# A change to a kernel

A Trainium2 kernel in raw Bass. Each change is traced through the code before it is run; then its result is given, and at the end why.

## The inputs

From the reference program:

~~~python
D_MODEL = 1024
BATCH = 1
SEQ = 512
DEPTH = 2
DEC_BATCH = 8
DEC_SEQ = 16
PAST_LEN = 256
CHUNK = 64
Q_BLOCK = 128
D_PLE = 256
N_HEADS_A = 8
QK_NOPE = 64
QK_ROPE = 32
V_HEAD = 64
KV_LORA = 128
Q_LORA = 256
WIDTH_A = N_HEADS_A * V_HEAD
CONV_CH = D_MODEL // 2
CONV_W = 31
CONV_STATE = CONV_W - 1
D_MIX = WIDTH_A + CONV_CH
D_IN = Q_LORA + KV_LORA + QK_ROPE + WIDTH_A + 2 * CONV_CH + CONV_CH
ROPE_THETA = 10000.0
ATTN_SCALE = (QK_NOPE + QK_ROPE) ** -0.5
EPS = 1e-6
NEG_INF = -1e30
kernel_name = "hymba_mla_conformer_stream_step"
_drawn_inputs = setup_inputs
def setup_inputs(seed: int = 0) -> dict:
    key = jax.random.key(seed)
    ks = jax.random.split(key, 24)
    f32 = jnp.float32
    def nrm(k, shape, scale=1.0):
        return jax.random.normal(k, shape, f32) * scale
    def gain(k, shape):
        return 1.0 + 0.05 * jax.random.normal(k, shape, f32)
    return {
        'x_prompt': nrm(ks[0], (BATCH, SEQ, D_MODEL)),
        'x_sample': nrm(ks[1], (DEC_BATCH, DEC_SEQ, D_MODEL)),
        'cache_ckv': nrm(ks[2], (DEPTH, DEC_BATCH, PAST_LEN, KV_LORA)),
        'cache_krope': nrm(ks[3], (DEPTH, DEC_BATCH, PAST_LEN, QK_ROPE)),
        'state_conv': nrm(ks[4], (DEPTH, DEC_BATCH, CONV_STATE, CONV_CH), 0.5),
        'p_prompt': nrm(ks[5], (DEPTH, BATCH, SEQ, D_PLE)),
        'p_sample': nrm(ks[6], (DEPTH, DEC_BATCH, DEC_SEQ, D_PLE)),
        'ln_in': gain(ks[7], (DEPTH, D_MODEL)),
        'w_in': nrm(ks[8], (DEPTH, D_MODEL, D_IN), D_MODEL ** -0.5),
        'ln_q': gain(ks[9], (DEPTH, Q_LORA)),
        'w_q_b': nrm(ks[10], (DEPTH, Q_LORA, N_HEADS_A * (QK_NOPE + QK_ROPE)), Q_LORA ** -0.5),
        'ln_kv': gain(ks[11], (DEPTH, KV_LORA)),
        'w_kv_b': nrm(ks[12], (DEPTH, KV_LORA, N_HEADS_A * (QK_NOPE + V_HEAD)), KV_LORA ** -0.5),
        'conv_w': nrm(ks[13], (DEPTH, CONV_W, CONV_CH), CONV_W ** -0.5),
        'conv_b': nrm(ks[14], (DEPTH, CONV_CH), 0.01),
        'ln_conv_g': gain(ks[15], (DEPTH, CONV_CH)),
        'ln_conv_b': nrm(ks[16], (DEPTH, CONV_CH), 0.01),
        'ln_out_a': gain(ks[17], (DEPTH, WIDTH_A)),
        'ln_out_c': gain(ks[18], (DEPTH, CONV_CH)),
        'w_out': nrm(ks[19], (DEPTH, D_MIX, D_MODEL), D_MIX ** -0.5),
        'w_pe': nrm(ks[20], (DEPTH, D_PLE, D_MODEL), D_PLE ** -0.5),
        'ln_pg': gain(ks[21], (DEPTH, D_MODEL)),
        'w_pg': nrm(ks[22], (DEPTH, D_MODEL, D_MODEL), D_MODEL ** -0.5),
        'ln_f': gain(ks[23], (D_MODEL,)),
    }
def setup_inputs(seed=0):
    import zlib
    import numpy as np
    out = dict(_drawn_inputs(seed))
    spreads = {}
    factors = {'conv_b': 3.813, 'ln_conv_b': 7.398, 'ln_pg': 5.656}
    for name, (base, spread) in spreads.items():
        noise = np.random.default_rng([zlib.crc32(name.encode()), seed]).standard_normal(out[name].shape)
        drawn = base * np.exp(spread * noise) if base else spread * noise
        out[name] = __import__('jax').numpy.asarray(drawn.astype(out[name].dtype))
    for name, factor in factors.items():
        out[name] = (out[name] * factor).astype(out[name].dtype)
    return out
~~~

## The kernel

This version passes the check below. Parts that the changes do not touch are left out, as marked.

~~~python
from contextlib import ExitStack
import concourse.bass as bass
from concourse import mybir
ALU = mybir.AluOpType
ACT = mybir.ActivationFunctionType
F32 = mybir.dt.float32
F32R = mybir.dt.float32r
I32 = mybir.dt.int32
BF16 = mybir.dt.bfloat16
P = 128
D = 1024
SEQ = 512
DEPTH = 2
NB, NS, PAST = 8, 16, 256
PLE = 256
HEADS, NOPE, ROPE, VH = 8, 64, 32, 64
LORA, QLORA = 128, 256
CH, TAPS = 512, 31
STATE = TAPS - 1
SCALE = float(NOPE + ROPE) ** -0.5
EPS = 1e-6
NEG = -1e30
TILES = SEQ // P + 1
TOK = TILES * P
# ... lines 25 to 30 stand in the diff
BLK = {name: i for i, name in enumerate(BLOCKS)}
ZCOL = {"zA": (0, NZ), "ga": (NZ, 512), "uv": (NZ + 512, 512), "ug": (NZ + 1024, 512), "gc": (NZ + 1536, 512)}
def input_order(block):
    return (2, 3, 0, 1) if block == "o0" else (0, 1, 2, 3)
CHUNKS = [(b, c) for b in BLOCKS for c in ((0,) if b[:2] == "pe" else input_order(b))]
PARTS = [c for c in CHUNKS if c[0][:2] != "pe"]
PART = {c: i for i, c in enumerate(PARTS)}
UNITS = HEADS * (SEQ // P)
QUANTA = [(b, c, t) for b in ("gc", "ga") for c in range(4) for t in range(TILES)]
EARLY = 2 * TILES
FILL = {}
for _q in range(EARLY, len(QUANTA)):
    FILL[_q - EARLY] = _q
# ... lines 44 to 50 stand in the diff
    turn = [0]
    def cyc(*names):
        for n in names:
            order["STO"[turn[0] % 3]].append(n)
            turn[0] += 1
# ... lines 56 to 59 left out
    cyc("uk0", "uk1", "st0", "st1", "p0", "p1", "p2")
    for t in range(TILES):
        cyc(("u", t))
# ... lines 63 to 79 stand in the diff
        if i == 0:
            order["O"].append(("oh", h))
        if i == 1 and h < HEADS - 1:
            order["T"].append(("k", h + 1))
        if i == 2 and h < HEADS - 1:
            order["T"].append(("q", h + 1))
        if 0 <= NB + u - CONV_OUT < TILES:
            order["T"].append(("cv", NB + u - CONV_OUT))
        order["T"].append(("p", NB + u))
# ... lines 89 to 95 left out
def build(nc, a):
    ctx = ExitStack()
    plan = shared_bank_plan()
    with ctx:
        def sb(name, shape, dt=F32):
            return ctx.enter_context(nc.sbuf_tensor(name, shape, dt))
        H = sb("H", [P, TILES, D])
        Y = H
        XHI = sb("XHI", [P, TILES, KT, P], F32R)
        XLO = sb("XLO", [P, TILES, KT, P], F32R)
        WR = sb("WR", [P, RAW, 2, 512])
# ... lines 107 to 109 left out
        PTR = sb("PTR", [P, 2, TOK])
        UT = sb("UT", [P, 4, STATE + SEQ])
        UTS = sb("UTS", [P, 4, NB, STATE + NS])
        VT = sb("VT", [P, 4 * TOK])
        VTv = VT[:, :].rearrange("p (t c e) -> p t c e", c=4, e=P)
        WQ = sb("WQ", [P, 2, HEADS, 128])
        WKV = sb("WKV", [P, HEADS, 128])
        Z = sb("Z", [P, TILES, NZ + ROPE])
        CQT = sb("CQT", [P, 2, TOK])
        CKVT = sb("CKVT", [P, TOK])
        KRS = sb("KRS", [P, P])
        V = sb("V", [P, 4, 512])
        QL = V[:, 0:2, :].rearrange("p a (s h t) -> p (a s) h t", h=HEADS, t=NS)
        OL = sb("OL", [P, HEADS, P])
        UKT = OL
        KH = sb("KH", [P, 2, 512])
        QH = sb("QH", [P, 2, 512])
# ... lines 127 to 146 stand in the diff
        MS = sb("MS", [P, 32])
        RS = sb("RS", [P, 32])
# ... lines 149 to 156 stand in the diff
        BN6 = sb("BN6", [P, TILES, 6])
        MV = sb("MV", [P, TILES, 2])
        G_IN, G_PG, G_OUT, G_Q, G_CB = 0, 8, 16, 24, 26
        acc = [ctx.enter_context(nc.psum_tensor(f"acc{t}", [P, 512], F32)) for t in range(TILES)]
        shared = {b: ctx.enter_context(nc.psum_tensor(f"shared{b}", [P, 512], F32)) for b in "STO"}
        sems = []
        def sem(name):
            s = ctx.enter_context(nc.semaphore(name))
            sems.append(s)
            return s
        filled = {b: sem(f"filled_{b}") for b in "STO"}
        drained = {b: sem(f"drained_{b}") for b in "STO"}
        acc_filled = [sem(f"acc_filled{t}") for t in range(TILES)]
        acc_drained = [sem(f"acc_drained{t}") for t in range(TILES)]
        w_loaded = [sem(f"w_loaded{i}") for i in range(RAW)]
# ... lines 172 to 180 left out
        p_in = sem("p_in")
        wq_in = sem("wq_in")
        wq_rot = sem("wq_rot")
# ... lines 184 to 190 stand in the diff
        latents_ready = sem("latents_ready")
        gated = sem("gated")
        exped = sem("exped")
# ... lines 194 to 209 left out
        const_in = sem("const_in")
        const_set = sem("const_set")
        y_stored = sem("y_stored")
        def bank(name):
            return shared[plan[name][0]]
        def fill_wait(eng, name):
            b, i = plan[name]
            if i:
                eng.wait_ge(drained[b], i)
        def fill_inc(ins, name):
            ins.then_inc(filled[plan[name][0]], 1)
        def filled_wait(eng, name):
            b, i = plan[name]
            eng.wait_ge(filled[b], i + 1)
        def drain_inc(ins, name):
            ins.then_inc(drained[plan[name][0]], 1)
        def copied_wait(eng, name):
            b, i = plan[name]
            eng.wait_ge(drained[b], i + 1)
# ... lines 229 to 235 left out
        def rsqrt(eng, chain, src, dst, n):
            half = NR[:, 0, 0:n]
# ... lines 238 to 249 left out
        def part_used(eng, i):
            name, c = PARTS[i]
            if c == input_order(name)[-1]:
                eng.wait_ge(acc_filled[TILES - 1], BLK[name] + 1)
# ... lines 254 to 261 left out
        def raw_slot(i):
            j = CHUNKS.index(PARTS[i])
            return j, WR[:, j % RAW, :, 0:width(PARTS[i][0])]
        spill = nc.dram_tensor("residual_spill", (P, TILES, D), F32, kind="Internal").ap()
        with nc.Block() as block:
            @block.sync
            def _(sp):
                sp.dma_start(H[:, 0:4, :], a["x_prompt"].rearrange("o (t p) d -> p (o t) d", p=P)).then_inc(const_in, 16)
                sp.dma_start(H[:, 4, :], a["x_sample"].rearrange("b s d -> (b s) d")).then_inc(const_in, 16)
# ... lines 271 to 284 stand in the diff
            with nc.Block() as block:
                @block.sync
                def _(sp):
                    for name, g, n in (("ln_in", G_IN, 8), ("ln_pg", G_PG, 8), ("ln_out_a", G_OUT, 4),
                                       ("ln_out_c", G_OUT + 4, 4), ("ln_q", G_Q, 2), ("conv_b", G_CB, 4)):
                        sp.dma_start(ROWS[g:g + n, :], at(name).rearrange("o (k p) -> (o k) p", p=P)).then_inc(rows_in, 16)
                    def chunk(j):
                        name, c = CHUNKS[j]
                        if j >= RAW:
                            before = CHUNKS[j - RAW]
                            if before in PART:
                                sp.wait_ge(split_ready, PART[before] + 1)
                            else:
                                sp.wait_ge(acc_filled[TILES - 1], BLK[before[0]] + 1)
# ... lines 299 to 302 left out
                        src = at(w)[:, 2 * P * c:2 * P * (c + 1), col:col + n]
                        sp.dma_start(WR[:, j % RAW, :, 0:n],
                                     src.rearrange("o (k p) n -> p (o k) n", p=P)).then_inc(w_loaded[j % RAW], 16)
                    chunk(0)
                    chunk(1)
                    sp.dma_start(VT[0:TAPS, 1024:1536], at("conv_w").rearrange("o k c -> (o k) c")).then_inc(taps_in, 16)
                    sp.dma_start(WKV[:, :, :], at("w_kv_b").rearrange("o r (h e) -> (o r) h e", e=128)).then_inc(wkv_in, 16)
                    sp.dma_start(VT[0:120, 0:1024].rearrange("p (a c) -> p a c", a=2),
                                 at("state_conv").rearrange("o (a b) j c -> (b j) (o a) c", a=2)).then_inc(state_in, 16)
                    sp.dma_start(OTOK[:, 0:4, 0:PLE], at("p_prompt").rearrange("l o (t p) d -> p (l o t) d", p=P)).then_inc(p_in, 16)
                    sp.dma_start(OTOK[:, 4, 0:PLE], at("p_sample").rearrange("o b s d -> (o b s) d")).then_inc(p_in, 16)
                    chunk(2)
                    for k in range(2):
                        sp.dma_start(WQ[:, k, :, 0:NOPE + ROPE],
                                     at("w_q_b")[:, P * k:P * (k + 1), :].rearrange("o p (h e) -> (o p) h e", h=HEADS)).then_inc(wq_in, 16)
                    sp.dma_start(LNKV[:, :], at("ln_kv").to_broadcast([P, LORA])).then_inc(lnkv_in, 16)
                    sp.dma_start(spill, H[:, :, :]).then_inc(spilled, 16)
# ... lines 320 to 322 left out
                    sp.wait_ge(spilled, 16)
                    for t in range(TILES):
                        filled_wait(sp, ("y", t, 0))
                        sp.dma_start(H[:, t, :], spill[:, t, :]).then_inc(h_in, 16)
# ... lines 327 to 329 left out
                def _(pe):
                    mm = nc.tensor.matmul
                    def flip(out, in_):
                        rows = in_.shape[0]
                        return nc.tensor.transpose(out, in_, IDENT[0:rows, 0:rows])
                    def quad(name):
                        return bank(name)[:, :].rearrange("p (j t) -> p j t", t=P)
                    fill_wait(pe, "gain")
                    pe.wait_ge(rows_in, 16 * 6)
                    fill_inc(flip(bank("gain")[:, 0:30], ROWS[:, :]), "gain")
                    fill_wait(pe, "taps")
# ... lines 341 to 344 left out
                    def flip_half(name, src):
                        g = name[2]
                        fill_wait(pe, name)
# ... lines 348 to 377 left out
                    def quantum(name, c, t):
# ... lines 379 to 383 left out
                        if first and BLK[name]:
                            pe.wait_ge(acc_drained[t], BLK[name])
                        for k in range(2):
                            hi, lo = XHI[:, t, 2 * c + k, :], XLO[:, t, 2 * c + k, :]
# ... lines 388 to 392 left out
                        if final:
                            last.then_inc(acc_filled[t], 1)
                        elif t == TILES - 1:
                            last.then_inc(piece_used, 1)
                    for name in ("uv", "ug"):
                        for c in range(4):
                            for t in range(TILES):
                                if name == "uv":
                                    copied_wait(pe, ("x", t, c // 2))
# ... lines 402 to 406 left out
                    for c in range(4):
                        if c == 2:
                            for t in range(TILES):
                                name = ("u", t)
                                fill_wait(pe, name)
# ... lines 412 to 420 left out
                    for t in range(TILES):
                        name = ("small", t)
                        fill_wait(pe, name)
# ... lines 424 to 430 left out
                    for t in range(TILES):
                        copied_wait(pe, ("small", t))
                    for g in range(2):
                        name = f"qs{g}"
                        fill_wait(pe, name)
# ... lines 436 to 440 left out
                    copied_wait(pe, "uk0")
                    copied_wait(pe, "uk1")
                    for g in range(2):
                        name = f"ql{g}"
                        fill_wait(pe, name)
                        copied_wait(pe, f"qs{g}")
                        for j in range(4):
                            last = mm(quad(name)[:, j, :], UKT[0:NOPE, 4 * g + j, :], QS[0:NOPE, :, 4 * g + j, :],
                                      start=True, stop=True)
                        fill_inc(last, name)
# ... lines 451 to 463 stand in the diff
                        fill_wait(pe, name)
                        for j in range(w // P):
                            last = flip(quad(name)[:, j, :], SB[:, n % 2, P * j:P * (j + 1)])
                        fill_inc(last, name)
                    def sample_values(s):
                        name = ("o", s)
                        fill_wait(pe, name)
# ... lines 471 to 482 stand in the diff
                        q_lat = QL[:, s, :, :].rearrange("p h t -> p (h t)")
                        q_rot = QS[NOPE:P, s, :, :].rearrange("p h t -> p (h t)")
                        mm(bank(name)[:, 0:PAST], q_lat, CTK[:, 0:PAST], start=True, stop=False)
                        mm(bank(name)[:, 0:PAST], q_rot, CTK[NOPE:P, PAST:2 * PAST], start=False, stop=True)
                        new = bank(name)[:, PAST:PAST + P]
# ... lines 488 to 510 stand in the diff
                        fill_inc(mm(bank(name)[0:NOPE, :], WKV[:, h, 0:NOPE], CKVT[:, 0:SEQ], start=True, stop=True), name)
                    def queries(h):
                        name = ("q", h)
                        fill_wait(pe, name)
                        for k in range(2):
                            last = mm(bank(name)[:, :], WQ[:, k, h, :], CQT[:, k, 0:SEQ], start=(k == 0), stop=(k == 1))
                        fill_inc(last, name)
                    def scores(u):
                        h, i = divmod(u, 4)
                        name = ("s", NB + u)
                        fill_wait(pe, name)
                        if i == 0:
                            copied_wait(pe, ("k", h))
                            copied_wait(pe, ("q", h))
# ... lines 525 to 527 left out
                    def values(u):
# ... lines 529 to 531 left out
                        if i == 0:
                            fill_wait(pe, name)
                        copied_wait(pe, ("p", n))
                        for j in range(i + 1):
                            last = mm(quad(name)[:, i, :], PT[:, n % 2, j, :], V[:, j, P * (h // 2):P * (h // 2 + 1)],
                                      start=(j == 0), stop=(j == i))
                        if i == 3:
# ... lines 539 to 544 stand in the diff
                    for u in range(UNITS):
                        h, i = divmod(u, 4)
                        if u < UNITS - 1:
                            scores(u + 1)
                        if u:
                            values(u - 1)
                        if i == 1 and h < HEADS - 1:
                            keys(h + 1)
# ... lines 553 to 558 stand in the diff
                            fill_wait(pe, name)
                            pe.wait_ge(conv_done, 8 * TAPS)
                            for c in range(4):
                                last = flip(quad(name)[:, c, :], VTv[:, t, c, :])
                            fill_inc(last, name)
# ... lines 564 to 582 stand in the diff
                    for c in (2, 3):
                        for t in range(TILES):
                            copied_wait(pe, ("y", t, 1))
# ... lines 586 to 589 left out
                    for c in (0, 1):
                        for t in range(TILES):
                            copied_wait(pe, ("y", t, 0))
                            quantum("o0", c, t)
                    def flip_h(t):
                        pe.wait_ge(acc_drained[t], BLK["o1"] + 1)
# ... lines 596 to 604 left out
                    for name in ("pg0", "pg1"):
                        for c in range(4):
                            for t in range(TILES):
                                if name == "pg0":
                                    copied_wait(pe, ("h", t, c // 2))
                                quantum(name, c, t)
                @block.scalar
                def _(act):
# ... lines 613 to 621 left out
                    def copy(out, in_, scale=None):
                        return av(out, in_, ACT.Copy) if scale is None else av(out, in_, ACT.Copy, scale=scale)
                    def quad(name):
                        return bank(name)[:, :].rearrange("p (j t) -> p j t", t=P)
                    def high(i):
                        j, raw = raw_slot(i)
                        act.wait_ge(w_loaded[j % RAW], 16 * (j // RAW + 1))
# ... lines 629 to 633 left out
                    def high_half(name):
                        _, t, g = name
                        filled_wait(act, name)
                        copy(XHI[:, t, 4 * g:4 * g + 4, :], quad(name)).then_inc(half_hi, 1)
                    copied_wait(act, "gain")
# ... lines 639 to 646 left out
                    for g in range(2):
                        name = f"uk{g}"
                        filled_wait(act, name)
                        drain_inc(copy(UKT[0:NOPE, 4 * g:4 * g + 4, :], quad(name)[0:NOPE, :, :]), name)
# ... lines 651 to 658 left out
                    for g in range(3):
# ... lines 660 to 662 left out
                        for k in range(2):
                            src = bank(name)[:, 0:2 * P * m].rearrange("p (t k e) -> p k t e", k=2, e=P)[:, k]
# ... lines 665 to 698 left out
                    for t in range(TILES):
                        name = ("u", t)
                        filled_wait(act, name)
                        if t < TILES - 1:
                            drain_inc(copy(UT[:, :, STATE + P * t:STATE + P * (t + 1)], quad(name)), name)
                        else:
# ... lines 705 to 707 left out
                            drain_inc(last, name)
                    leave(12, latent_out)
                    for t in range(TILES):
                        act.wait_ge(acc_drained[t], BLK["zA"] + 1)
# ... lines 712 to 715 left out
                    for t in range(TILES):
                        copy(Z[:, t, 0:QLORA], Z[:, t, 0:QLORA], RS[:, 5 + t:6 + t]).then_inc(cq_scaled, 1)
                    for t in range(TILES):
                        name = ("small", t)
                        filled_wait(act, name)
# ... lines 721 to 724 left out
                        if t < TILES - 1:
                            copy(KH[NOPE:P, 0, cols], quad(name)[NOPE:P, 3, :])
                            drain_inc(copy(KH[NOPE:P, 1, cols], quad(name)[NOPE:P, 3, :]), name)
                        else:
                            drain_inc(copy(KRS[NOPE:P, :], quad(name)[NOPE:P, 3, :]), name)
                    for g in range(2):
                        name = f"ql{g}"
                        filled_wait(act, name)
                        for j in range(4):
                            last = copy(QL[:, :, 4 * g + j, :], quad(name)[:, j, :].rearrange("p (s t) -> p s t", t=NS))
                        drain_inc(last, name)
                    high(15)
                    def filler_out(n):
# ... lines 738 to 744 left out
                        act.wait_ge(acc_filled[t], BLK[name] + 1)
# ... lines 746 to 750 left out
                    def probs(n, w):
                        copied_wait(act, ("s", n))
                        av(SB[:, n % 2, 0:w], SB[:, n % 2, 0:w], ACT.Exp, scale=-1.0, bias=NBIAS[:, n:n + 1],
                           accum_out=SUMS[:, n:n + 1]).then_inc(exped, 1)
                    def probs_out(n, k):
                        name = ("p", n)
                        filled_wait(act, name)
                        drain_inc(copy(PT[:, n % 2, 0:k, :], quad(name)[:, 0:k, :]), name)
                    def cache_out(s):
                        name = ("c", s)
                        filled_wait(act, name)
                        drain_inc(copy(CTK[:, :], bank(name)[:, :]), name)
                    def sample_out(s):
                        name = ("o", s)
# ... lines 765 to 779 stand in the diff
                        filled_wait(act, name)
# ... lines 781 to 791 stand in the diff
                            keys_out(h + 1)
                        probs(NB + u, P * (i + 1))
                        filler_out(NB + u)
                        t = NB + u - CONV_OUT
                        if 0 <= t < TILES:
                            name = ("cv", t)
                            filled_wait(act, name)
                            drain_inc(copy(VTv[:, t, :, :], quad(name)), name)
# ... lines 800 to 803 left out
                    for t in range(TILES):
# ... lines 805 to 808 left out
                        av(TH[:, k % 2, :], VT[:, 512 * t:512 * (t + 1)], ACT.Tanh, scale=0.5).then_inc(v_tanh, 1)
# ... lines 810 to 814 left out
                    def embedding_out(half):
                        for t in range(TILES):
                            act.wait_ge(acc_filled[t], BLK["pe0"] + half + 1)
                            out = OTOK[:, t, :] if half == 0 else VT[:, 512 * t:512 * (t + 1)]
                            copy(out, acc[t][:, :]).then_inc(acc_drained[t], 1)
# ... lines 820 to 822 left out
                    for t in range(TILES):
                        copy(Y[:, t, 512:1024], Y[:, t, 512:1024], RS[:, 20 + t:21 + t]).then_inc(yc_scaled, 1)
# ... lines 825 to 837 left out
                    for t in range(TILES):
                        act.wait_ge(acc_drained[t], BLK["o1"] + 1)
# ... lines 840 to 843 left out
                    def pg_out(half, t):
                        act.wait_ge(acc_filled[t], BLK["pg0"] + half + 1)
# ... lines 846 to 852 left out
                def _(dve):
                    chain = Chain(dve, dve_chain)
                    tt, stt = nc.vector.tensor_tensor, nc.vector.scalar_tensor_tensor
                    def quad(name):
                        return bank(name)[:, :].rearrange("p (j t) -> p j t", t=P)
                    filled_wait(dve, "gain")
# ... lines 859 to 862 left out
                    def low(i):
                        _, raw = raw_slot(i)
# ... lines 865 to 871 left out
                    def low_half(name):
                        _, t, g = name
# ... lines 874 to 898 left out
                    def tap(k):
                        n = 8 * k
                        for c in range(4):
                            w = CWT[:, c, k:k + 1]
                            bias = GT[:, G_CB + c:G_CB + c + 1]
                            for part in range(2):
                                if part == 0:
                                    out = VTv[:, 0:4, c, :]
                                    src = UT[:, c, k:k + SEQ].rearrange("p (t e) -> p t e", e=P)
                                else:
                                    out = VTv[:, 4, c, :].rearrange("p (b j) -> p b j", b=NB)
                                    src = UTS[:, c, :, k:k + NS]
                                if k == 0:
                                    ins = nc.vector.tensor_scalar(out, src, w, bias, ALU.mult, ALU.add)
                                else:
                                    dve.wait_ge(conv_done, n - 7)
                                    ins = stt(out=out, in0=src, scalar=w, in1=out, op0=ALU.mult, op1=ALU.add)
                                ins.then_inc(conv_done, 1)
                                n += 1
                    low(10)
                    low(11)
                    for t in range(TILES):
                        copied_wait(dve, ("u", t))
# ... lines 922 to 940 left out
                    tt(kr, KRA[:, :, :, :], KRB[:, :, :, :], ALU.add).then_inc(latents_ready, 1)
                    low(14)
                    for g in range(2):
                        name = f"qs{g}"
                        filled_wait(dve, name)
# ... lines 946 to 949 left out
                        drain_inc(last, name)
                    low(15)
                    def mask(n, w, add):
                        name = ("s", n)
                        filled_wait(dve, name)
                        drain_inc(nc.vector.tensor_tensor_reduce(SB[:, n % 2, 0:w], bank(name)[:, 0:w], add, -SCALE, 3e38,
                                                                 ALU.add, ALU.min, NBIAS[:, n:n + 1]), name)
                    def filler_gate(n):
# ... lines 958 to 960 left out
                            return
                        name, c, t = QUANTA[FILL[n]]
                        if c == 3:
# ... lines 964 to 977 stand in the diff
                        filled_wait(dve, name)
                        drain_inc(tt(QH[:, h % 2, :], bank(name)[:, :], ROPET[:, 0:SEQ], ALU.mult), name)
                    def head_out(h):
# ... lines 981 to 984 left out
                        filled_wait(dve, name)
                        own = quad(name)[:, :, VH * (h % 2):VH * (h % 2 + 1)]
                        drain_inc(tt(OTOK[:, 0:4, VH * h:VH * (h + 1)], own,
                                     RSUM[:, n:n + 4].unsqueeze(2).to_broadcast([P, 4, VH]), ALU.mult), name)
                    def normed(t):
                        v = VT[:, 512 * t:512 * (t + 1)]
                        chain.link(nc.vector.tensor_scalar(v, v, MV[:, t, 0:1], RSV[:, t:t + 1], ALU.subtract, ALU.mult))
                        tt(v, v, LCG, ALU.mult).then_inc(ln_scaled, 1)
                    def layer_norm(n):
                        n -= CONV_OUT
                        if 0 <= n < TILES:
                            copied_wait(dve, ("cv", n))
                            nc.vector.bn_stats(BN6[:, n, :], VT[:, 512 * n:512 * (n + 1)]).then_inc(stats_ready, 1)
# ... lines 998 to 1005 left out
                            dve.wait_ge(lnconv_in, 32)
                            for t in range(2):
                                normed(t)
# ... lines 1009 to 1014 stand in the diff
                        if u < UNITS - 1:
                            w = P * ((i + 1) % 4 + 1)
                            mask(NB + u + 1, w, MASK[:, 512 - w:512])
                        if i == 0 and h:
                            head_out(h - 1)
                        if i == 2 and h < HEADS - 1:
                            queries_out(h + 1)
                        for k in TAP[NB + u]:
# ... lines 1023 to 1026 left out
                    copied_wait(dve, ("oh", HEADS - 1))
                    copied_wait(dve, "oa")
# ... lines 1029 to 1052 left out
                    def onto_residual(half, t):
                        dve.wait_ge(acc_filled[t], BLK["o0"] + half + 1)
                        hh = H[:, t, 512 * half:512 * (half + 1)]
                        tt(hh, hh, acc[t][:, :], ALU.add).then_inc(acc_drained[t], 1)
# ... lines 1057 to 1078 left out
                    for half in range(2):
                        for t in range(TILES):
                            emb = OTOK[:, t, :] if half == 0 else VT[:, 512 * t:512 * (t + 1)]
                            gate(emb, emb, acc_drained[t], BLK["pg0"] + half + 1).then_inc(gated, 1)
                            if half == 0 and t == 1:
                                low(33)
                            dve.wait_ge(gated, 21 + 5 * half + t)
                            hh = H[:, t, 512 * half:512 * (half + 1)]
                            stt(out=hh, in0=emb, scalar=0.5, in1=hh, op0=ALU.mult, op1=ALU.add).then_inc(h_done, 1)
                        if half == 0:
                            low(34)
                            low(35)
                @block.gpsimd
# ... lines 1092 to 1104 stand in the diff
                    for name, rows, col, n in (("new_ckv", None, QLORA, LORA), ("new_krope", None, NZ - ROPE, ROPE)):
                        pool.dma_start(at(name + "_prompt").rearrange("l o (t p) r -> p (l o t) r", p=P),
                                       Z[:, 0:4, col:col + n]).then_inc(latents_stored, 16)
                        pool.dma_start(at(name + "_sample").rearrange("o b s r -> (o b s) r"),
                                       Z[:, 4, col:col + n]).then_inc(latents_stored, 16)
                    pool.wait_ge(gated, TILES)
                    pool.dma_start(at("new_conv_prompt").rearrange("l o s c -> (l o s) c"),
                                   Y[P - STATE:P, TILES - 2, 512:1024]).then_inc(u_stored, 16)
# ... lines 1113 to 1120 stand in the diff
                    pool.dma_start(LCB, at("ln_conv_b").to_broadcast([P, CH])).then_inc(lnconv_in, 16)
                    pool.wait_ge(lnconv_in, 32)
                    for t in range(TILES):
                        pool.wait_ge(ln_scaled, t + 1)
                        v = VT[:, 512 * t:512 * (t + 1)]
# ... lines 1126 to 1133 left out
        with nc.Block() as block:
            @block.sync
            def _(sp):
                sp.dma_start(LNF, a["ln_f"].unsqueeze(0).to_broadcast([P, D])).then_inc(const_in, 16)
                for t in range(TILES):
                    sp.wait_ge(h_done, t + 1)
                    dst = a["y_prompt"][0, P * t:P * (t + 1), :] if t < 4 else a["y_sample"].rearrange("b s d -> (b s) d")
                    sp.dma_start(dst, H[:, t, :]).then_inc(y_stored, 16)
                sp.wait_ge(y_stored, 16 * TILES)
            @block.scalar
            def _(act):
# ... lines 1145 to 1150 left out
            def _(dve):
# ... lines 1152 to 1154 left out
                dve.wait_ge(const_in, 16)
# ... lines 1156 to 1166 left out
def constants():
    import numpy as np
    f = np.float32
    half = ROPE // 2
    inv = (f(10000.0) ** (-np.arange(half, dtype=f) / f(half))).astype(f)
    pos = np.concatenate([np.arange(SEQ), np.tile(PAST + np.arange(NS), NB)]).astype(f)
    ang = pos[:, None] * inv[None, :]
    cos, sin = np.cos(ang).astype(f), np.sin(ang).astype(f)
    ropet = np.ones((P, TOK), f)
    ropet[64:80] = cos.T
    ropet[80:96] = cos.T
# ... lines 1178 to 1189 stand in the diff
    from concourse import mybir as _mybir
    from concourse.bass_utils import run_bass_kernel_spmd as _run
    nc = _bacc.Bacc("TRN2", target_bir_lowering=False, num_devices=1)
    given = {name: _np.ascontiguousarray(inputs[name]) for name in _INS}
# ... lines 1194 to 1203 left out
~~~

## The check

Each version is built for the chip and then run in the instruction-level simulator with its race detector on. The run must end, and the outputs must be finite and agree with the reference within bounds. A version can fail by a data race, a semaphore race, a deadlock, NaN or inf, wrong values, a read of memory that it has not written, or a refusal by the build. The simulator fills memory that was never written with NaN and refuses most reads of bytes that still belong to an earlier tile.

## Change 1, to the kernel above

~~~diff
--- before.py
+++ after.py
@@ -25,6 +25,7 @@
 KT = D // P
 RAW = 3
 SPLIT = 2
+CACHED = 4
 NZ = QLORA + LORA + ROPE
 MAGIC = float(0x5F3759DF)
 BLOCKS = ["uv", "ug", "zA", "gc", "ga", "pe0", "pe1", "o0", "o1", "pg0", "pg1"]
@@ -44,7 +45,10 @@
 TAP = {-1: list(range(5))}
 _left = list(range(5, TAPS))
 for _n in range(NB + UNITS):
+    if _n == NB:
+        TAP["turn"] = [_left.pop(0) for _ in range(2)]
     TAP[_n] = [_left.pop(0)] if _left and (_n < NB or _n % 8 != 7) else []
+EMBED = UNITS - 8
 CONV_OUT = NB + 21
 def shared_bank_plan():
     order = {"S": [], "T": [], "O": []}
@@ -63,17 +67,17 @@
     for t in range(TILES):
         cyc(("small", t))
     cyc("qs0", "qs1", "ql0", "ql1")
-    order["T"].append(("c", 0))
+    order["T"] += [("c", 0), ("c", 1)]
     for s in range(NB):
         order["S"].append(("s", s))
         order["O"].append(("o", s))
-        if s < NB - 1:
-            order["T"].append(("c", s + 1))
+        if s < NB - 2:
+            order["T"].append(("c", s + 2))
         order["T"].append(("p", s))
+    order["T"] += [("k", 0), ("q", 0)]
     for j in range(4):
         cyc(("v", j))
     order["S"].append("oa")
-    order["T"] += [("k", 0), ("q", 0)]
     for u in range(UNITS):
         h, i = divmod(u, 4)
         order["S"].append(("s", NB + u))
@@ -127,20 +131,20 @@
         QS = QH[:, :, :].rearrange("p a (s h t) -> p (a s) h t", h=HEADS, t=NS)
         SB = sb("SB", [P, 2, 512])
         PT = sb("PT", [P, 2, 4, P])
-        CKV = sb("CKV", [P, 2, 2, LORA])
-        CKR = sb("CKR", [P, 2, 2, 128])
+        CKV = V[:, 2:4, :].rearrange("p a (b j r) -> p (a b) j r", b=2, r=LORA)
+        CKR = sb("CKR", [P, CACHED, 2, 128])
         CTK = sb("CTK", [P, 512])
         TH = sb("TH", [P, 2, 512])
-        ROWS = sb("ROWS", [30, P])
+        ROWS = VT[0:30, 1536:1536 + P]
         GT = sb("GT", [P, 30])
         CWT = sb("CWT", [P, 4, TAPS])
         LNKV = sb("LNKV", [P, LORA])
-        LCG = CKV[:, :, :, :].rearrange("p a b r -> p (a b r)")
+        LCG = sb("LCG", [P, CH])[:, :]
         LCB = CTK[:, :]
         IDENT = sb("IDENT", [P, P])
         ROPET = sb("ROPET", [P, TOK])
         ROPEK = sb("ROPEK", [P, TILES, 4, 16])
-        MASK = sb("MASK", [P, 512])
+        MASK = sb("MASK", [P, 512], BF16)
         MROW = sb("MROW", [1, 240])
         ONES = sb("ONES", [1, P])
         JUNK = sb("JUNK", [P, D], BF16)
@@ -149,8 +153,8 @@
         HR = sb("HR", [P, 8])
         NR = sb("NR", [P, 3, 16])
         RSV = sb("RSV", [P, TILES])
-        KRA = sb("KRA", [P, TILES, 2, 16])
-        KRB = sb("KRB", [P, TILES, 2, 16])
+        KRA = SB[:, 0, 0:32 * TILES].rearrange("p (t a e) -> p t a e", t=TILES, a=2)
+        KRB = SB[:, 1, 0:32 * TILES].rearrange("p (t a e) -> p t a e", t=TILES, a=2)
         NBIAS = sb("NBIAS", [P, NB + UNITS])
         SUMS = sb("SUMS", [P, NB + UNITS])
         RSUM = sb("RSUM", [P, NB + UNITS])
@@ -184,7 +188,7 @@
         wkv_in = sem("wkv_in")
         lnkv_in = sem("lnkv_in")
         lnconv_in = sem("lnconv_in")
-        cache_in = [sem(f"cache_in{i}") for i in range(2)]
+        cache_in = [sem(f"cache_in{i}") for i in range(CACHED)]
         squares = sem("squares")
         rstd_ready = sem("rstd_ready")
         cq_scaled = sem("cq_scaled")
@@ -271,14 +275,16 @@
                 sp.dma_start(IDENT[:, :], a["c_ident"]).then_inc(const_in, 16)
                 sp.dma_start(ROPET[:, :], a["c_ropet"]).then_inc(const_in, 16)
                 sp.dma_start(ROPEK[:, :, :, :], a["c_ropek"]).then_inc(const_in, 16)
-                sp.dma_start(MASK[:, :], a["c_mask"]).then_inc(const_in, 16)
                 sp.dma_start(MROW[:, :], a["c_mrow"]).then_inc(const_in, 16)
-                sp.wait_ge(const_in, 16 * 7)
+                sp.wait_ge(const_in, 16 * 6)
             @block.gpsimd
             def _(pool):
                 nc.gpsimd.memset(UT[:, :, 0:STATE], 0.0).then_inc(const_set, 1)
                 nc.gpsimd.memset(CKR[:, :, :, 0:NOPE], 0.0).then_inc(const_set, 1)
                 nc.gpsimd.memset(ONES[:, :], 1.0).then_inc(const_set, 1)
+                nc.gpsimd.memset(MASK[:, :], 0.0).then_inc(const_set, 1)
+                pool.wait_ge(const_set, 4)
+                nc.gpsimd.memset(MASK[0:P // 2, 512 - P // 2:512], NEG).then_inc(const_set, 1)
         with nc.Fori(0, DEPTH) as layer:
             def at(name):
                 return a[name][bass.ds(layer, 1)]
@@ -451,13 +457,24 @@
                     def filler(n):
                         if n in FILL:
                             quantum(*QUANTA[FILL[n]])
+                    def embed(half, t):
+                        if t == 0:
+                            j = CHUNKS.index((f"pe{half}", 0))
+                            pe.wait_ge(w_loaded[j % RAW], 16 * (j // RAW + 1))
+                        pe.wait_ge(acc_drained[t], BLK["pe0"] + half)
+                        slot = CHUNKS.index((f"pe{half}", 0)) % RAW
+                        for k in range(2):
+                            last = mm(acc[t][:, :], PTR[:, k, P * t:P * (t + 1)], WR[:, slot, k, :],
+                                      start=(k == 0), stop=(k == 1))
+                        last.then_inc(acc_filled[t], 1)
                     def flip_cache(s):
                         name = ("c", s)
                         fill_wait(pe, name)
-                        pe.wait_ge(cache_in[s % 2], 48 * (s // 2 + 1))
+                        slot = s % CACHED
+                        pe.wait_ge(cache_in[slot], 48 * (s // CACHED + 1))
                         for j in range(2):
-                            flip(quad(name)[:, j, :], CKV[:, s % 2, j, :])
-                            last = flip(quad(name)[:, 2 + j, :], CKR[:, s % 2, j, :])
+                            flip(quad(name)[:, j, :], CKV[:, slot, j, :])
+                            last = flip(quad(name)[:, 2 + j, :], CKR[:, slot, j, :])
                         fill_inc(last, name)
                     def flip_probs(n, w):
                         name = ("p", n)
@@ -471,12 +488,10 @@
                         copied_wait(pe, ("p", s))
                         out = bank(name)[:, 0:P]
                         for j in range(2):
-                            mm(out, CKV[:, s % 2, j, :], PT[:, s % 2, j, :], start=(j == 0), stop=False)
+                            mm(out, CKV[:, s % CACHED, j, :], PT[:, s % 2, j, :], start=(j == 0), stop=False)
                         fill_inc(mm(out, Z[:, TILES - 1, QLORA:QLORA + LORA], PT[:, s % 2, 2, :],
                                     start=False, stop=True), name)
-                    copied_wait(pe, "ql1")
-                    flip_cache(0)
-                    for s in range(NB):
+                    def sample_scores(s):
                         name = ("s", s)
                         fill_wait(pe, name)
                         copied_wait(pe, ("c", s))
@@ -488,23 +503,20 @@
                         mm(new, q_lat, CKVT[:, SEQ:TOK], start=True, stop=False)
                         mm(new, q_rot, KRS[NOPE:P, :], start=False, stop=False)
                         fill_inc(mm(new, ONES[:, :], MROW[:, 112 - NS * s:240 - NS * s], start=False, stop=True), name)
+                    copied_wait(pe, "ql1")
+                    flip_cache(0)
+                    sample_scores(0)
+                    flip_cache(1)
+                    for s in range(NB):
+                        if s < NB - 1:
+                            sample_scores(s + 1)
                         if s:
                             sample_values(s - 1)
-                        if s < NB - 1:
-                            flip_cache(s + 1)
+                        if s < NB - 2:
+                            flip_cache(s + 2)
                         filler(s)
                         pe.wait_ge(p_scaled, s + 1)
                         flip_probs(s, PAST + P)
-                    sample_values(NB - 1)
-                    for j in range(4):
-                        name = ("v", j)
-                        fill_wait(pe, name)
-                        fill_inc(mm(bank(name)[:, :], CKVT[:, P * j:P * (j + 1)], WKV[:, :, NOPE:P], start=True, stop=True), name)
-                    fill_wait(pe, "oa")
-                    copied_wait(pe, ("o", NB - 1))
-                    for h in range(HEADS):
-                        last = mm(bank("oa")[:, VH * h:VH * (h + 1)], OL[:, h, :], WKV[:, h, NOPE:P], start=True, stop=True)
-                    fill_inc(last, "oa")
                     def keys(h):
                         name = ("k", h)
                         fill_wait(pe, name)
@@ -539,6 +551,16 @@
                             fill_inc(last, name)
                     keys(0)
                     queries(0)
+                    sample_values(NB - 1)
+                    for j in range(4):
+                        name = ("v", j)
+                        fill_wait(pe, name)
+                        fill_inc(mm(bank(name)[:, :], CKVT[:, P * j:P * (j + 1)], WKV[:, :, NOPE:P], start=True, stop=True), name)
+                    fill_wait(pe, "oa")
+                    copied_wait(pe, ("o", NB - 1))
+                    for h in range(HEADS):
+                        last = mm(bank("oa")[:, VH * h:VH * (h + 1)], OL[:, h, :], WKV[:, h, NOPE:P], start=True, stop=True)
+                    fill_inc(last, "oa")
                     for j in range(4):
                         copied_wait(pe, ("v", j))
                     scores(0)
@@ -553,6 +575,10 @@
                         if i == 2 and h < HEADS - 1:
                             queries(h + 1)
                         filler(NB + u)
+                        if 0 <= u - EMBED < TILES:
+                            if u == EMBED:
+                                copied_wait(pe, "p2")
+                            embed(0, u - EMBED)
                         t = NB + u - CONV_OUT
                         if 0 <= t < TILES:
                             name = ("cv", t)
@@ -564,19 +590,8 @@
                         pe.wait_ge(exped, NB + u + 1)
                         flip_probs(NB + u, P * (i + 1))
                     values(UNITS - 1)
-                    def embed(half):
-                        j = CHUNKS.index((f"pe{half}", 0))
-                        pe.wait_ge(w_loaded[j % RAW], 16 * (j // RAW + 1))
-                        for t in range(TILES):
-                            pe.wait_ge(acc_drained[t], BLK["pe0"] + half)
-                            for k in range(2):
-                                last = mm(acc[t][:, :], PTR[:, k, P * t:P * (t + 1)], WR[:, j % RAW, k, :],
-                                          start=(k == 0), stop=(k == 1))
-                            last.then_inc(acc_filled[t], 1)
-                    for g in range(3):
-                        copied_wait(pe, f"p{g}")
-                    embed(0)
-                    embed(1)
+                    for t in range(TILES):
+                        embed(1, t)
                     for t in range(TILES):
                         pe.wait_ge(yc_scaled, t + 1)
                         flip_half(("y", t, 1), Y[:, t, :])
@@ -765,15 +780,21 @@
                         filled_wait(act, name)
                         drain_inc(copy(OL[:, :, NS * s:NS * (s + 1)],
                                        bank(name)[:, 0:P].rearrange("p (h t) -> p h t", h=HEADS)), name)
+                    def keys_out(h):
+                        name = ("k", h)
+                        filled_wait(act, name)
+                        drain_inc(copy(KH[0:NOPE, h % 2, :], bank(name)[0:NOPE, :]), name)
                     cache_out(0)
+                    cache_out(1)
                     for s in range(NB):
+                        probs(s, PAST + P)
                         if s:
                             sample_out(s - 1)
-                        if s < NB - 1:
-                            cache_out(s + 1)
-                        probs(s, PAST + P)
+                        if s < NB - 2:
+                            cache_out(s + 2)
                         filler_out(s)
                         probs_out(s, 3)
+                    keys_out(0)
                     sample_out(NB - 1)
                     for j in range(4):
                         name = ("v", j)
@@ -781,11 +802,6 @@
                         drain_inc(copy(V[:, j, :], bank(name)[:, :]), name)
                     filled_wait(act, "oa")
                     drain_inc(copy(OTOK[:, TILES - 1, :], bank("oa")[:, :]), "oa")
-                    def keys_out(h):
-                        name = ("k", h)
-                        filled_wait(act, name)
-                        drain_inc(copy(KH[0:NOPE, h % 2, :], bank(name)[0:NOPE, :]), name)
-                    keys_out(0)
                     for u in range(UNITS):
                         h, i = divmod(u, 4)
                         if i == 1 and h < HEADS - 1:
@@ -964,14 +980,16 @@
                             col = 0 if name == "ga" else 512
                             y = Y[:, t, col:col + 512]
                             gate(y, y, acc_drained[t], BLK[name] + 1).then_inc(gated, 1)
+                    mask(0, PAST + P, MASK[:, 0:PAST + P])
                     for s in range(NB):
-                        mask(s, PAST + P, MASK[:, 0:PAST + P])
-                        for k in TAP[s]:
-                            tap(k)
                         dve.wait_ge(exped, s + 1)
                         chain.link(nc.vector.reciprocal(RSUM[:, s:s + 1], SUMS[:, s:s + 1]))
                         nc.vector.tensor_scalar(SB[:, s % 2, 0:PAST + P], SB[:, s % 2, 0:PAST + P],
                                                 RSUM[:, s:s + 1], None, ALU.mult).then_inc(p_scaled, 1)
+                        if s < NB - 1:
+                            mask(s + 1, PAST + P, MASK[:, 0:PAST + P])
+                        for k in TAP[s]:
+                            tap(k)
                         filler_gate(s)
                     def queries_out(h):
                         name = ("q", h)
@@ -1009,6 +1027,8 @@
                         elif n in (TILES + 2, TILES + 3, TILES + 4):
                             normed(n - TILES)
                     queries_out(0)
+                    for k in TAP["turn"]:
+                        tap(k)
                     mask(NB, P, MASK[:, 512 - P:512])
                     for u in range(UNITS):
                         h, i = divmod(u, 4)
@@ -1092,13 +1112,14 @@
                 def _(pool):
                     def load_cache(s):
                         src = a["cache_ckv"][bass.ds(layer, 1), s]
-                        pool.dma_start(CKV[:, s % 2, :, :], src.rearrange("o (j p) r -> p (o j) r", p=P)).then_inc(cache_in[s % 2], 16)
+                        slot = s % CACHED
+                        pool.dma_start(CKV[:, slot, :, :], src.rearrange("o (j p) r -> p (o j) r", p=P)).then_inc(cache_in[slot], 16)
                         src = a["cache_krope"][bass.ds(layer, 1), s].rearrange("o (j p) r -> p (o j) r", p=P)
                         for k in range(2):
                             lo = NOPE + ROPE * k
-                            pool.dma_start(CKR[:, s % 2, :, lo:lo + ROPE], src).then_inc(cache_in[s % 2], 16)
-                    load_cache(0)
-                    load_cache(1)
+                            pool.dma_start(CKR[:, slot, :, lo:lo + ROPE], src).then_inc(cache_in[slot], 16)
+                    for s in range(CACHED):
+                        load_cache(s)
                     pool.dma_start(a["new_conv_sample"][bass.ds(layer, 1), :, 0:STATE - NS, :],
                                    a["state_conv"][bass.ds(layer, 1), :, NS:STATE, :]).then_inc(states_stored, 16)
                     pool.wait_ge(latents_ready, 1)
@@ -1113,8 +1134,8 @@
                     for s in range(NB):
                         pool.dma_start(a["new_conv_sample"][bass.ds(layer, 1), s, STATE - NS:STATE, :].rearrange("o s c -> (o s) c"),
                                        Y[NS * s:NS * (s + 1), TILES - 1, 512:1024]).then_inc(u_stored, 16)
-                    for s in range(2, NB):
-                        filled_wait(pool, ("o", s - 2))
+                    for s in range(CACHED, NB):
+                        filled_wait(pool, ("o", s - CACHED))
                         load_cache(s)
                     filled_wait(pool, ("o", NB - 1))
                     pool.dma_start(LCG, at("ln_conv_g").to_broadcast([P, CH])).then_inc(lnconv_in, 16)
@@ -1178,12 +1199,9 @@
     ropet[96:112] = -sin.T
     ropet[112:128] = sin.T
     ropek = np.stack([cos, cos, -sin, sin], axis=1).reshape(TILES, P, 4, half).transpose(1, 0, 2, 3)
-    mask = np.zeros((P, 512), f)
-    mask[0:64, 448:512] = NEG
     mrow = np.full((1, 240), NEG, f)
     mrow[0, 112:128] = 0.0
-    return {"c_ident": np.eye(P, dtype=f), "c_ropet": ropet, "c_ropek": np.ascontiguousarray(ropek),
-            "c_mask": mask, "c_mrow": mrow}
+    return {"c_ident": np.eye(P, dtype=f), "c_ropet": ropet, "c_ropek": np.ascontiguousarray(ropek), "c_mrow": mrow}
 def kernel(**inputs):
     import numpy as _np
     import concourse.bacc as _bacc
~~~

### Trace

1. Hunks in order.
- Constants: `CACHED = 4`, `EMBED = UNITS - 8` = 24, `TAP["turn"]` takes two taps.
- Plan: T bank gets `c0, c1` first, then `c(s+2)`; `k0, q0` come before the `v` cycle.
- Buffers: CKV becomes a view of `V[:, 2:4]`, CKR has 4 slots, ROWS is a view of VT, LCG has its own tensor, MASK is BF16, KRA/KRB are views of SB.
- `cache_in`: 4 semaphores. `const_in` wait 16*6; MASK built by GpSimd memsets.
- PE: `embed(half, t)`, slots `s % CACHED`, `sample_scores(s + 1)` hoisted, keys/queries before `sample_values(7)`, `embed(0, ·)` inside the unit loop.
- ACT: two `cache_out` ahead, `probs` first, `keys_out(0)` before `sample_out(7)`.
- DVE: `mask(s + 1)` after the scaling of s; turn taps.
- Pool: four loads up front, later ones wait on `("o", s - CACHED)`. `c_mask` is removed.

2. Space per partition: CKV −2048, CKR +2048, LCG +2048, ROWS −512, MASK −1024, KRA/KRB −1280. Net −768 bytes, so SBUF does not grow.

3. View shapes. `V[:, 2:4, :]` with b=2, r=128 gives j=2; a strides 512 and b strides 256, so (a b) merges into 4 slots. `SB[:, 0, 0:160]` with t=5, a=2 gives e=16. ROWS is `VT[0:30, 1536:1664]`; VT is 4*640 = 2560 wide.

4. Does ROWS collide inside VT? `conv_w` goes to 1024:1536 and `state_conv` to 0:1024. Tap 0 writes all of VT, on the DVE; that engine begins with `filled_wait(dve, "gain")`, and the gain fill is the transpose that reads ROWS. Closed.

5. Constants. The remaining `const_in` DMAs are H twice, IDENT, ROPET, ROPEK and MROW: 6, matching the wait. The MASK zero memset is the fourth `const_set` increment; `pool.wait_ge(const_set, 4)` precedes the NEG memset of rows 0:64, columns 448:512, the same content as the old constant. MASK is read only in the layer block, after this Block. In `mask`, MASK is one SBUF input beside one PSUM input, both from partition 0; the Vector page says a stream element is converted to fp32 at its own dtype, and BF16 holds about -1e30. NBIAS and SB stay F32.

6. KRA/KRB in SB. The last reader is `tt(kr, KRA, KRB)` on DVE; `mask(0)` on the same queue writes SB slot 0 after `low(14)`, two qs groups and `low(15)`. The Trainium skill's Vector page says the next op does not start until the pipe empties; and the last reader increments `latents_ready`, PE waits for it before it fills `qs0` and `s0`, and DVE waits for both fills before `mask(0)` writes. ACT and PE touch SB only after mask or p_scaled. Closed.

7. T plan against PE issue. Plan: c0, c1, c2, p0, c3, p1, …, c7, p5, p6, p7, k0, q0, then v's. PE: `flip_cache(0)`, `sample_scores(0)`, `flip_cache(1)`; s=0: `flip_cache(2)`, `flip_probs(0)`; s=5: c7, p5; s=6, 7: p only; then `keys(0)`, `queries(0)`. They match. S: s0…s7, v's, oa. O: o0…o7, v's. `sample_values(7)` is issued before the v loop, so O matches.

8. CTK is a single buffer while two caches are transposed ahead: is it overwritten early? `cache_out(1)` waits for filled c1, issued after `sample_scores(0)` on PE. `cache_out(s + 2)` waits for a flip issued after `sample_scores(s + 1)`. The TensorE page says MATMULs complete in program order. Closed.

9. SB slots with the mask one ahead. `mask(s + 1)` replaces probabilities s−1, whose reader is `flip_probs(s - 1)`. DVE has waited `exped ≥ s + 1`; ACT issues `probs(s)` after `probs_out(s - 1)`, which waited for filled p(s−1). For s=7 no mask follows in the loop; `mask(8)` follows `exped ≥ 8`, hence `probs_out(6)`. `mask(9)` waits for scores issued after `flip_probs(7)`. PT: `probs_out(s)` waits for p(s), issued after `sample_values(s - 1)`, so slot s−2 is free.

10. Deadlock by hand.
- s=0: DVE `mask(0)`, ACT `probs(0)`. PE `sample_scores(1)` needs s0 drained and c1 copied, both done. `flip_cache(2)` needs c1 drained. `flip_probs(0)` needs c2 drained, and ACT reaches `cache_out(2)` before `probs_out(0)`; p_scaled 1 comes from DVE before `mask(1)`.
- s=4: PE `sample_scores(5)` needs `mask(4)`, from DVE trip 3. `sample_values(3)` needs p3 and o2 drained, both from ACT trip 3 at latest. `flip_cache(6)` needs `cache_in[2] ≥ 96`; Pool waits for o2, filled in PE trip 3. ACT `sample_out(3)`, `cache_out(6)`, then the filler and p4 follow.
- s=7: p7 drained, then k0; `keys_out(0)` follows `probs_out(7)` on ACT and unlocks `queries(0)`. `sample_out(7)` meets `sample_values(7)` next. Any v in T needs q0 drained, which DVE does in `queries_out(0)` before the turn taps. No cycle in the printed waits; internals of `filler_out` and `filler_gate` are left out, but their relative order with `filler` and `flip_probs` is kept.

11. Cache buffers. Slot 0: load 0 gives 48, load 4 gives 96; load 4 waits for filled o0, after both `flip_cache(0)` and the values reading CKV slot 0. Three DMAs share one semaphore, but only their full sum is awaited, and the next load is ordered after that wait. CKR columns 0:64 are memset in all four slots and 64:128 come from two DMAs.
ACT's v copies overwrite `V[:, 2:4]` after `sample_out(7)`, hence after o7, the last CKV read. QL in `V[:, 0:2]` was last read by `sample_scores(7)`, earlier on PE. LCB in CTK loads after o7 too.
Pool's earlier `gated ≥ TILES` wait needs an early group: the waits in DVE's last loop start at `21 + 5 * half + t`, so 20 gates precede them in fives, and a u group comes before gc and ga. It guards an earlier store and is not a new cycle.

12. QS shares QH. `queries_out(0)` waits for q0, issued after `sample_scores(7)`, the last QS reader. `keys_out(0)` writes `KH[0:NOPE, 0]`, away from the rope rows. Closed.

13. Taps. TAP[-1] 0–4, n=0..7: 5–12, turn 13, 14; n=8..14: 15–21; n=16..22: 22–28; n=24, 25: 29, 30. DVE runs them ascending, so `conv_done, n - 7` holds. All 248 increments precede `cv` at n=29.

14. Early embed. Units 24..28 take t=0..4, n=32..36. The last ga quantum is q=39, n=29 (u=21). The wait `acc_drained[t] ≥ 5` is met by drains for ga. Chunk 20 (pe0) sits in WR slot 2 and waits `split_ready ≥ 18`; ga's c=1 part must be split before its quanta, n=15..19. Count: w_loaded[2] 16*7. Chunk 23 reuses slot 2 only after `acc_filled[4] ≥ 6`, set by `embed(0, 4)`. `embed(1, t)` waits `acc_drained[t] ≥ 6`, from `embedding_out(0)`, and its t=0 call waits w_loaded[0] ≥ 16*8.
The p0 and p1 waits vanished: is PTR complete? PE has since passed `fill_wait` on later names of S, T and O; each count covers those earlier drains. Closed.
OTOK is written by `embedding_out`, whose place on ACT is kept after the unit loop.

15. LCG is loaded under the same `lnconv_in` 32 waits. `a["c_mask"]` has no printed reader left; the host lines binding constants are left out, as are lines 89–95.

16. Nothing found that fails. The riskiest new access is CKV inside V, closed by `filled_wait(act, name)` for o7 in `sample_out(7)` before the v copies; next is the single CTK, closed by PE order. Remaining doubt lies in the BF16 operand of `tensor_tensor_reduce`, aliases in omitted lines and host binding. The forecast is a pass.

Verdict before the run: it passes the check (chance of passing: 86 in 100).

### Result

The version passed the check.

## Why change 1 passed

A near version was refused by the build:

~~~text
AssertionError: ran out of SBUF while allocating tensor KRA (dt.float32[128, 5, 2, 16]); need 640B, have 76B (base=229268, top=229344)
  line 1220, in kernel: build(nc, aps)
  line 156, in build: KRA = sb("KRA", [P, TILES, 2, 16])
  line 105, in sb: return ctx.enter_context(nc.sbuf_tensor(name, shape, dt))
~~~

From that version to this one (the hunks that bear on the fault; one other is left out):

~~~diff
--- before.py
+++ after.py
@@ -136,14 +136,14 @@
         CTK = sb("CTK", [P, 512])
         TH = sb("TH", [P, 2, 512])
-        ROWS = sb("ROWS", [30, P])
+        ROWS = VT[0:30, 1536:1536 + P]
         GT = sb("GT", [P, 30])
         CWT = sb("CWT", [P, 4, TAPS])
         LNKV = sb("LNKV", [P, LORA])
-        LCG = sb("LCG", [P, CH])
+        LCG = sb("LCG", [P, CH])[:, :]
         LCB = CTK[:, :]
         IDENT = sb("IDENT", [P, P])
         ROPET = sb("ROPET", [P, TOK])
         ROPEK = sb("ROPEK", [P, TILES, 4, 16])
-        MASK = sb("MASK", [P, 512])
+        MASK = sb("MASK", [P, 512], BF16)
         MROW = sb("MROW", [1, 240])
         ONES = sb("ONES", [1, P])
@@ -154,6 +154,6 @@
         NR = sb("NR", [P, 3, 16])
         RSV = sb("RSV", [P, TILES])
-        KRA = sb("KRA", [P, TILES, 2, 16])
-        KRB = sb("KRB", [P, TILES, 2, 16])
+        KRA = SB[:, 0, 0:32 * TILES].rearrange("p (t a e) -> p t a e", t=TILES, a=2)
+        KRB = SB[:, 1, 0:32 * TILES].rearrange("p (t a e) -> p t a e", t=TILES, a=2)
         NBIAS = sb("NBIAS", [P, NB + UNITS])
         SUMS = sb("SUMS", [P, NB + UNITS])
@@ -276,7 +276,6 @@
                 sp.dma_start(ROPET[:, :], a["c_ropet"]).then_inc(const_in, 16)
                 sp.dma_start(ROPEK[:, :, :, :], a["c_ropek"]).then_inc(const_in, 16)
-                sp.dma_start(MASK[:, :], a["c_mask"]).then_inc(const_in, 16)
                 sp.dma_start(MROW[:, :], a["c_mrow"]).then_inc(const_in, 16)
-                sp.wait_ge(const_in, 16 * 7)
+                sp.wait_ge(const_in, 16 * 6)
             @block.gpsimd
             def _(pool):
@@ -284,4 +283,7 @@
                 nc.gpsimd.memset(CKR[:, :, :, 0:NOPE], 0.0).then_inc(const_set, 1)
                 nc.gpsimd.memset(ONES[:, :], 1.0).then_inc(const_set, 1)
+                nc.gpsimd.memset(MASK[:, :], 0.0).then_inc(const_set, 1)
+                pool.wait_ge(const_set, 4)
+                nc.gpsimd.memset(MASK[0:P // 2, 512 - P // 2:512], NEG).then_inc(const_set, 1)
         with nc.Fori(0, DEPTH) as layer:
             def at(name):
~~~

The easiest break was space. Giving CKR `CACHED` slots adds 2048 B per partition and a separate LCG adds 2048 B, while moving CKV into `V[:, 2:4, :]` returns only 2048 B: net +2048 B.

The near version had exactly that growth and stopped at `KRA = sb("KRA", [P, TILES, 2, 16])`: need 640 B, have 76 B. The lines that differ free 512 B (ROWS in VT), 1024 B (MASK as BF16) and 1280 B (KRA and KRB in SB), 2816 B in all. At the point where KRA stood, the base becomes 229268 − 1536 = 227732. The remaining tensors (NBIAS, SUMS, RSUM, BN6, MV) take 640 B, reaching about 228,400, under the message's top of 229344.

The rule, that every allocation must fit under that top, comes from the message. The Trainium skill's SBUF page gives 224 KiB active and about 208 KiB usable per partition; the message's top is an address near 224 KiB, and the message does not say where allocation starts, so the two figures need not conflict.

The aliases hold by order: ROWS is read before "gain" is filled, and KRA/KRB are read before `mask(0)`. The DMA page lets only GpSimd cast, so a BF16 MASK could not keep its F32 load on `sp`; the memsets replace it, with `pool.wait_ge(const_set, 4)` between the overlapping writes.

On a chip. No chip run of this version is shown, and a pass in the simulator leaves that open.

The trace in hindsight. Step 2 decided space: its net −768 recounts correctly, and the near version's refusal confirms the limit was real. Steps 4 and 6 cover the aliases that bought the room.

Step 6 is false in "the next op does not start until the pipe empties": the Vector page adds that an op that is not held starts earlier. The alias is better supported by the waits between read and overwrite: the last reader increments `latents_ready`, PE waits for it before it fills `qs0`, and DVE waits for that fill before `mask(0)`.

The counts in steps 5, 7, 9, 13 and 14 recount correctly. The `gated` part of step 11, the filler part of step 10, the OTOK remark in step 14 and the host binding in step 15 rested on left-out lines; the pass settles them for the checker, along with the BF16 operand.

To carry over. When a change deepens a buffer and gives an alias its own tensor in a nearly full SBUF, sum the bytes of every allocation changed. Then check that each alias paying for them has its last read ordered before the host buffer's next write.
